# A change to a kernel

A Trainium2 kernel in Tile. Each change is traced through the code before it is run; then its result is given, and at the end why.

## The inputs

From the reference program:

~~~python
D_MODEL = 2048
BATCH = 1
SEQ = 512
DEPTH = 2
N_MIXERS = 2
NORM_EPS = 1e-6
ATT_HEADS = 16
ATT_HEAD_DIM = 128
ATT_WIDTH = ATT_HEADS * ATT_HEAD_DIM
IDX_HEADS = 16
IDX_HEAD_DIM = 64
TOPK_MAX = 256
Q_BLOCK = 128
A_IN = 4 * ATT_WIDTH + IDX_HEADS * IDX_HEAD_DIM + IDX_HEAD_DIM + IDX_HEADS
REL_BUCKETS = 32
REL_MAX_DIST = 128
SSM_EXPAND = 2
SSM_INNER = SSM_EXPAND * D_MODEL
SSM_HEAD_DIM = 64
SSM_HEADS = SSM_INNER // SSM_HEAD_DIM
SSM_GROUPS = 8
SSM_STATE = 128
SSM_CONV = 4
SSM_CHUNK = 128
SSM_CONV_CH = SSM_INNER + 2 * SSM_GROUPS * SSM_STATE
B_IN = SSM_INNER + SSM_CONV_CH + SSM_HEADS
N_A_LAYERS = (DEPTH + N_MIXERS - 1) // N_MIXERS
N_B_LAYERS = DEPTH // N_MIXERS
kernel_name = "hybrid_dsa_ssd_interleaved"
_drawn_inputs = setup_inputs
def setup_inputs(seed: int = 0) -> dict:
    key = jax.random.key(seed)
    ks = jax.random.split(key, 16)
    f32 = jnp.float32
    x = jax.random.normal(ks[0], (BATCH, SEQ, D_MODEL), f32)
    norm_w = 1.0 + 0.02 * jax.random.normal(ks[1], (DEPTH, D_MODEL), f32)
    a_w_in = jax.random.normal(ks[2], (N_A_LAYERS, D_MODEL, A_IN), f32) * D_MODEL ** -0.5
    a_w_out = jax.random.normal(ks[3], (N_A_LAYERS, ATT_WIDTH, D_MODEL), f32) * ATT_WIDTH ** -0.5
    rel_bias = 0.5 * jax.random.normal(ks[4], (REL_BUCKETS, ATT_HEADS), f32)
    b_w_in = jax.random.normal(ks[5], (N_B_LAYERS, D_MODEL, B_IN), f32) * D_MODEL ** -0.5
    b_conv_w = jax.random.normal(ks[6], (N_B_LAYERS, SSM_CONV, SSM_CONV_CH), f32) * SSM_CONV ** -0.5
    b_conv_b = 0.01 * jax.random.normal(ks[7], (N_B_LAYERS, SSM_CONV_CH), f32)
    dt0 = jnp.exp(jax.random.uniform(ks[8], (N_B_LAYERS, SSM_HEADS), f32,
                                     math.log(1e-3), math.log(1e-1)))
    b_dt_bias = dt0 + jnp.log(-jnp.expm1(-dt0))
    b_a_log = jnp.log(jax.random.uniform(ks[9], (N_B_LAYERS, SSM_HEADS), f32, 1.0, 16.0))
    b_d = 1.0 + 0.1 * jax.random.normal(ks[10], (N_B_LAYERS, SSM_HEADS), f32)
    b_norm_w = 1.0 + 0.02 * jax.random.normal(ks[11], (N_B_LAYERS, SSM_INNER), f32)
    b_w_out = jax.random.normal(ks[12], (N_B_LAYERS, SSM_INNER, D_MODEL), f32) * SSM_INNER ** -0.5
    final_norm_w = 1.0 + 0.02 * jax.random.normal(ks[13], (D_MODEL,), f32)
    return {"x": x, "norm_w": norm_w, "a_w_in": a_w_in, "a_w_out": a_w_out, "rel_bias": rel_bias,
            "b_w_in": b_w_in, "b_conv_w": b_conv_w, "b_conv_b": b_conv_b, "b_dt_bias": b_dt_bias,
            "b_a_log": b_a_log, "b_d": b_d, "b_norm_w": b_norm_w, "b_w_out": b_w_out,
            "final_norm_w": final_norm_w}
def setup_inputs(seed=0):
    import zlib
    import numpy as np
    out = dict(_drawn_inputs(seed))
    spreads = {}
    factors = {'b_conv_b': 5.589, 'b_norm_w': 4.043, 'final_norm_w': 2.774}
    for name, (base, spread) in spreads.items():
        noise = np.random.default_rng([zlib.crc32(name.encode()), seed]).standard_normal(out[name].shape)
        drawn = base * np.exp(spread * noise) if base else spread * noise
        out[name] = __import__('jax').numpy.asarray(drawn.astype(out[name].dtype))
    for name, factor in factors.items():
        out[name] = (out[name] * factor).astype(out[name].dtype)
    return out
~~~

## The kernel

This version passes the check below. Parts that the changes do not touch are left out, as marked.

~~~python
import math
from contextlib import ExitStack
import numpy as np
import concourse.bass as bass
import concourse.tile as tile
from concourse import mybir
from concourse._compat import with_exitstack
F32 = mybir.dt.float32
F32R = mybir.dt.float32r
AF = mybir.ActivationFunctionType
ALU = mybir.AluOpType
AX = mybir.AxisListType.X
P = 128
S = 512
D = 2048
KD = D // P
NB = S // P
HA = 16
HI = 64
TOPK = 128
EPS = 1e-6
INNER = 4096
KI = INNER // P
HB = 64
G = 8
STATE = 128
LEAD = 3
HOP = 2
WARM = 10
NEG = -1e30
FILL = -1e37
GONE = -3e38
C_NW0, C_NW1, C_FW, C_BNW, C_CW, C_CB, C_D = 0, 16, 32, 48, 80, 272, 320
NCOLS = 352
# ... lines 35 to 51 left out
):
    nc = tc.nc
    ve, sc, te, gp, sy = nc.vector, nc.scalar, nc.tensor, nc.gpsimd, nc.sync
    const = ctx.enter_context(tc.tile_pool(name="const", bufs=1))
    raw_pool = ctx.enter_context(tc.tile_pool(name="raw", bufs=3))
    slots = ctx.enter_context(tc.tile_pool(name="slots", bufs=86))
    small = ctx.enter_context(tc.tile_pool(name="small", bufs=24))
    banks = ctx.enter_context(tc.tile_pool(name="banks", bufs=4, space=bass.MemoryType.PSUM))
    dram = ctx.enter_context(tc.tile_pool(name="dram", bufs=1, space=bass.MemoryType.DRAM))
    ctx.enter_context(tc.manual_schedule())
    def T(name, dt=F32):
        return slots.tile([P, S], dt, tag="u", name=name)
    def SM(name, n=4):
        return small.tile([P, 4], F32, tag="sm", name=name)[:, :n]
    def PS(name):
        return banks.tile([P, S], F32, tag="s", name=name)
    def PS2(name):
        return late_banks[0].tile([P, 2, S], F32, tag="y", name=name)
    early_banks = [ExitStack()]
    early_banks.append(early_banks[0].enter_context(
        tc.tile_pool(name="banks_a", bufs=4, space=bass.MemoryType.PSUM)))
    late_banks = []
    def PSA(name):
        return early_banks[1].tile([P, S], F32, tag="a", name=name)
    def change_banks():
        early_banks[0].close()
        late_banks.append(ctx.enter_context(tc.tile_pool(name="banks_b", bufs=2, space=bass.MemoryType.PSUM)))
    def f(ap):
        return ap.bitcast(F32)
    def mul(out, a, b):
        ve.tensor_tensor(out=out, in0=a, in1=b, op=ALU.mult)
    def add(out, a, b):
        ve.tensor_tensor(out=out, in0=a, in1=b, op=ALU.add)
    def sub(out, a, b):
        ve.tensor_tensor(out=out, in0=a, in1=b, op=ALU.subtract)
    def split(hi, lo, src):
        sc.copy(out=hi, in_=src)
        yield HOP
        sub(lo, src, f(hi))
    def split_scaled(name, src, col):
        hi, lo = T(name + "h", F32R), T(name + "l", F32R)
        sc.activation(out=hi, in_=src, func=AF.Copy, scale=col)
        yield HOP
        ve.scalar_tensor_tensor(out=lo, in0=src, scalar=col, in1=f(hi), op0=ALU.mult, op1=ALU.subtract)
        return hi, lo
    ones = const.tile([P, P], F32, name="ones")
    ve.memset(ones, 1.0)
    warm = PS("warm")
    for _ in range(WARM):
        te.matmul(warm[:, :P], ones, ones, start=True, stop=True)
    def keep_warm(n):
        w = PS("warm")
        for _ in range(n):
            te.matmul(w[:, :P], ones, ones, start=True, stop=True)
    cols = const.tile([P, NCOLS], F32, name="cols")
    heads = const.tile([HB, 2], F32, name="heads")
    nw0 = const.tile([P, KD], F32, name="nw0")
    sy.dma_start(out=nw0, in_=cols_in[:, C_NW0:C_NW1])
    def cols_load():
        sy.dma_start(out=cols, in_=cols_in)
    def scale_cols():
        ve.tensor_scalar(out=cols[:, C_CW:C_D], in0=cols[:, C_CW:C_D], scalar1=0.5, scalar2=None, op0=ALU.mult)
    def col(base, k):
        if base == C_NW0:
            return nw0[:, k : k + 1]
        return cols[:, base + k : base + k + 1]
    ident = const.tile([P, P], F32, name="ident")
    tri = const.tile([P, P], F32, name="tri")
    cmax = const.tile([P, P], F32, name="cmax")
    m0 = const.tile([P, P], F32, name="m0")
    ve.memset(cmax, 3e38)
    ve.memset(m0, 0.0)
    gp.affine_select(out=ident, in_=ones, pattern=[[1, P]], compare_op=ALU.is_equal, fill=0.0,
                     base=0, channel_multiplier=-1)
    gp.affine_select(out=tri, in_=ones, pattern=[[1, P]], compare_op=ALU.is_ge, fill=0.0,
                     base=0, channel_multiplier=-1)
    gp.affine_select(out=cmax, in_=cmax, pattern=[[-1, P]], compare_op=ALU.is_ge, fill=FILL,
                     base=0, channel_multiplier=1)
    gp.affine_select(out=m0, in_=m0, pattern=[[-1, P]], compare_op=ALU.is_ge, fill=NEG,
                     base=0, channel_multiplier=1)
    rbc = const.tile([P, S], F32, name="rbc")
    rcol = const.tile([P, 4], F32, name="rcol")
    sc.copy(out=rcol, in_=ones[:, :4])
    qscale = const.tile([P, 4], F32, name="qscale")
    iwc = const.tile([P, NB, HA], F32, name="iwc")
    dt_tok = const.tile([P, NB, HB], F32, name="dt_tok")
    aloc = const.tile([P, NB, HB], F32, name="aloc")
    dtd = const.tile([P, 2, HB], F32, name="dtd")
    negA = const.tile([HB, 1], F32, name="negA")
    threads = []
    now = [0]
    def spawn(gen, delay=1):
        threads.append([now[0] + delay, gen])
    def run(gen):
        if gen is not None:
            spawn(gen, 0)
            step_threads()
    def step_threads():
        for th in list(threads):
            while th[0] <= now[0]:
                try:
                    th[0] = now[0] + max(next(th[1]) or 1, 1)
                except StopIteration:
                    threads.remove(th)
                    break
    class Dense:
        def __init__(self, src, ncol, nk, operand, evac, t0=0, t1=S, packed=False, early=None,
                     order=None, keep=(), given=None, bank=None):
            self.bank = bank
            self.order = list(order or range(nk // 4))
            self.keep, self.given = keep, given
            self.src, self.ncol, self.nk, self.operand, self.evac = src, ncol, nk, operand, evac
            self.t0, self.t1, self.packed, self.early = t0, t1, packed, early
            self.raw = {}
            self.w = {}
        def load(self, c, eng=sy):
            r = raw_pool.tile([P, 16 * P], F32, tag="raw", name="raw")
            src = self.src if self.nk == 16 else self.src[c]
            eng.dma_start(out=r[:, : 16 * self.ncol], in_=src.rearrange("p k j -> p (k j)"))
            n = 4 * self.ncol
            for u in range(4):
                self.raw[4 * c + u] = r[:, u * n : (u + 1) * n]
        def split_hi(self, u):
            n = 4 * self.ncol
            if self.given and u in self.given.keep:
                return
            if self.packed:
                w = T("wp", F32R).rearrange("p (k j) -> p k j", k=4)
                self.w[u] = [w[:, :, : self.ncol], w[:, :, self.ncol : 2 * self.ncol], w[:, :, : 2 * self.ncol]]
            else:
                self.w[u] = [T(nm, F32R)[:, :n].rearrange("p (k j) -> p k j", k=4) for nm in ("wh", "wl")]
            sc.copy(out=self.w[u][0], in_=self.raw[u].rearrange("p (k j) -> p k j", k=4))
        def split_lo(self, u):
            if self.given and u in self.given.keep:
                return
            hi, lo = self.w[u][:2]
            sub(lo, self.raw.pop(u).rearrange("p (k j) -> p k j", k=4), f(hi))
        def mm(self, u, kk):
            first = u == self.order[0] and kk == 0
            if first:
                self.acc = self.bank() if self.bank else PS("acc")
            ts, m = slice(self.t0, self.t1), self.ncol
            out = self.acc[:, : self.t1 - self.t0]
            held = self.given.w if self.given and u in self.given.keep else self.w
            w = [a[:, kk] for a in held[u]]
            k = 4 * u + kk
            xh, xl = self.operand(k)
            last = u == self.order[-1] and kk == 3
            if self.packed:
                te.matmul(out[: 2 * m], w[2], xh[:, ts], start=first, stop=last, skip_group_check=True)
                te.matmul(out[:m], w[0], xl[:, ts], start=False, stop=last, skip_group_check=True)
            else:
                te.matmul(out[:m], w[0], xh[:, ts], start=first, stop=False)
                te.matmul(out[:m], w[0], xl[:, ts], start=False, stop=False)
                te.matmul(out[:m], w[1], xh[:, ts], start=False, stop=last)
            if kk == 3 and u not in self.keep:
                del held[u]
            if last:
                run(self.evac(out if self.packed else out[:m]))
    class TokenMajor:
        given, early = None, None
        def __init__(self, src, operand, evac):
            self.src, self.operand, self.evac, self.nk = src, operand, evac, 64
            self.raw, self.w = {}, {}
        def load(self, c, eng=sy):
            r = raw_pool.tile([P, 16 * P], F32, tag="raw", name="raw")
            eng.dma_start(out=r, in_=self.src[c].rearrange("p k j -> p (k j)"))
            for u in range(4):
                self.raw[4 * c + u] = r[:, u * S : (u + 1) * S]
        def split_hi(self, u):
            self.w[u] = [T("wh", F32R), T("wl", F32R)]
            sc.copy(out=self.w[u][0], in_=self.raw[u])
        def split_lo(self, u):
            sub(self.w[u][1], self.raw.pop(u), f(self.w[u][0]))
        def mm(self, u, b):
            if u == 0 and b == 0:
                self.acc = [PSA("vacc") for _ in range(NB)]
            wh, wl = self.w[u]
            xh, xl = self.operand(u)
            bs, out = slice(b * P, (b + 1) * P), self.acc[b]
            te.matmul(out, xh[:, bs], wh, start=u == 0, stop=False)
            te.matmul(out, xh[:, bs], wl, start=False, stop=False)
            te.matmul(out, xl[:, bs], wh, start=False, stop=u == 15)
            if b == NB - 1:
                del self.w[u]
            if u == 15:
                run(self.evac(out, b))
    class FourTiles:
        given, early, nk = None, True, 64
        def __init__(self, src, evacs, t0):
            self.src, self.evacs, self.t0 = src, evacs, t0
            self.raw, self.w = {}, {}
        def load(self, k):
            load_x(k)
            if k < 4:
                self.raw[k] = T("rawu").rearrange("p (t j) -> p t j", t=4)
                sy.dma_start(out=self.raw[k], in_=self.src[:4, :, k].rearrange("t p j -> p t j"))
            elif k % 4 == 0:
                r = raw_pool.tile([P, 16 * P], F32, tag="raw", name="raw").rearrange("p (t k j) -> p t k j", t=4, k=4)
                sy.dma_start(out=r, in_=self.src[:4, :, k : k + 4].rearrange("t p k j -> p t k j"))
                for i in range(4):
                    self.raw[k + i] = r[:, :, i]
        def split_hi(self, k):
            self.x = prep_x(k)
            next(self.x)
            self.w[k] = [T("wh", F32R), T("wl", F32R)]
            sc.copy(out=self.cut(self.w[k][0]), in_=self.raw[k])
        def split_lo(self, k):
            for _ in self.x:
                pass
            hi, lo = self.w[k]
            sub(self.cut(lo), self.raw.pop(k), f(self.cut(hi)))
        def cut(self, w):
            return w.rearrange("p (t j) -> p t j", t=4)
        def mm(self, k, t):
            if k == 0 and t == 0:
                self.acc = [PSA("acc4")[:, : S - self.t0] for _ in range(4)]
            wh, wl = [a[:, t * P : (t + 1) * P] for a in self.w[k]]
            xh, xl = [a[:, self.t0 :] for a in xhl[k]]
            te.matmul(self.acc[t], wh, xh, start=k == 0, stop=False)
            te.matmul(self.acc[t], wh, xl, start=False, stop=False)
            te.matmul(self.acc[t], wl, xh, start=False, stop=k == KD - 1)
            if t == 3:
                del self.w[k]
            if k == KD - 1:
                run(self.evacs[t](self.acc[t]))
    tiles = []
    units = []
    hooks = {}
    def dense(src, ncol, nk, operand, evac, **kw):
        d = Dense(src, ncol, nk, operand, evac, **kw)
        tiles.append(d)
        if d.early is None:
            for u in d.order:
                units.append((d, u))
        return d
    def at_unit(idx, fn):
        hooks.setdefault(idx, []).append(fn)
    def rms_chain(acc, count, want_cols, done):
        ss = PS("ss")
        for b in range(NB):
            te.matmul(ss[:, b : b + 1], acc[:, b * P : (b + 1) * P], ones[:, 0:1], start=True, stop=True)
        r = yield from rsqrt_cols(ss[:, :4], count)
        yield 4
        bc = PS("bc")
        for b in range(NB):
            te.matmul(bc[:, b * P : (b + 1) * P], r[:, b : b + 1].to_broadcast([P, P]), ident,
                      start=True, stop=True)
        ve.tensor_copy(out=rbc, in_=bc)
        if want_cols:
            ve.tensor_copy(out=rcol, in_=r)
        if done:
            done()
    def rsqrt_cols(ss, count):
        n = ss.shape[1]
        v, r, t = SM("v", n), SM("r", n), SM("t", n)
        ve.tensor_scalar(out=v, in0=ss, scalar1=1.0 / count, scalar2=EPS, op0=ALU.mult, op1=ALU.add)
        sc.activation(out=t, in_=v, func=AF.Sqrt)
        yield HOP
        ve.reciprocal(out=r, in_=t)
        mul(t, r, r)
        ve.scalar_tensor_tensor(out=t, in0=t, scalar=-0.5, in1=v, op0=ALU.mult, op1=ALU.mult)
        ve.scalar_tensor_tensor(out=r, in0=t, scalar=1.5, in1=r, op0=ALU.add, op1=ALU.mult)
        return r
    class SquareSum:
        def __init__(self):
            self.acc = None
        def push(self, x):
            q = T("sq")
            sc.activation(out=q, in_=x, func=AF.Square)
            yield HOP
            if self.acc is None:
                self.acc = q
            else:
                add(self.acc, self.acc, q)
    xf, xhl = {}, {}
    def load_x(k):
        xf[k] = T("x")
        sy.dma_start(out=xf[k], in_=xT[k])
    def prep_x(k):
        xhl[k] = yield from split_scaled("x", xf[k], col(C_NW0, k))
    opA = lambda k: xhl[k]
    sum0 = SquareSum()
    def square_x():
        for k in range(KD):
            yield from sum0.push(xf.pop(k))
            yield 1
        yield 4
        yield from rms_chain(sum0.acc, D, True, after_rms0)
    def after_rms0():
        ve.tensor_scalar(out=qscale, in0=rcol, scalar1=P ** -0.5, scalar2=None, op0=ALU.mult)
    bias_scr = dram.tile([HA, P * 385], F32, name="bias_scr")
    def bias_setup():
        rel, oh = T("rel"), T("oh")
        sy.dma_start(out=rel[:32, :HA], in_=rel_in)
        sy.dma_start(out=oh[:32, :384], in_=onehot_in)
        yield 16
        r = PS("r")
        te.matmul(r[:HA, :384], rel[:32, :HA], oh[:32, :384], start=True, stop=True)
        rs, c0 = T("rs"), SM("c0", 1)
        ve.tensor_copy(out=c0[:HA], in_=r[:HA, 0:1])
        ve.tensor_scalar(out=rs[:HA, :384], in0=r[:HA, :384], scalar1=c0[:HA], scalar2=None, op0=ALU.subtract)
        dst = bias_scr.rearrange("h (p m) -> h p m", m=385)[:, :, 0:384]
        for g in range(4):
            sy.dma_start(out=dst[:, 32 * g : 32 * g + 32], in_=rs[:HA, None, :384].to_broadcast([HA, 32, 384]))
            yield 24
    def bias_load(h):
        b = T("bias")
        src = bias_scr[h : h + 1, 127 : 127 + P * 384]
        src = src.rearrange("o (p m) -> (o p) m", m=384)[:, 0:256]
        sy.dma_start(out=b[:, :256], in_=src)
        return b[:, :256]
    iqhl = {}
    ikhl = []
    score = {}
    sel = {}
    def evac_iq(t):
        def go(ps):
            a, b = T("iqa", F32R), T("iqb", F32R)
            for q, h, l in ((a, slice(0, HI), slice(HI, P)), (b, slice(HI, P), slice(0, HI))):
                sc.copy(out=q[h, :384], in_=ps[h])
                yield HOP
                sub(q[l, :384], ps[h], f(q[h, :384]))
            iqhl[t] = (a, b)
        return go
    def evac_idx(ps):
        ik, iw = T("ik"), T("iw")
        mul(ik[:HI], ps[:HI], rbc[:HI])
        mul(iw[HI : HI + HA], ps[HI : HI + HA], rbc[HI : HI + HA])
        hi, la, lb = T("ikh", F32R), T("ikla", F32R), T("iklb", F32R)
        ve.memset(f(la[HI:]), 0.0)
        ve.memset(f(lb[:HI]), 0.0)
        yield 1
        yield from split(hi[:HI], la[:HI], ik[:HI])
        sy.dma_start(out=f(hi[HI:]), in_=f(hi[:HI]))
        sy.dma_start(out=f(lb[HI:]), in_=f(la[:HI]))
        ikhl.extend([hi, la, lb])
        spawn(index_thread(iw), 14)
    def index_thread(iw):
        pt = PS("iwt")
        for b in range(NB):
            te.transpose(pt[:, b * HA : (b + 1) * HA], iw[HI : HI + HA, b * P : (b + 1) * P],
                         ident[HI : HI + HA, HI : HI + HA])
        ve.tensor_tensor(out=iwc, in0=pt[:, : NB * HA].rearrange("p (b h) -> p b h", h=HA),
                         in1=rcol[:, :, None].to_broadcast([P, NB, HA]), op=ALU.mult)
        ve.tensor_scalar(out=iwc, in0=iwc, scalar1=(HA * HI) ** -0.5, scalar2=None, op0=ALU.mult)
        yield 1
        hi, *los = ikhl
        for i in range(1, NB):
            w = (i + 1) * P
            s = T("score")
            score[i] = s
            for h in range(HA):
                q = iqhl[h // 2][h % 2]
                qs = slice((i - 1) * P, i * P)
                ps = PS("dots") if h % 3 == 2 else PSA("dots")
                te.matmul(ps[:, :w], q[:, qs], hi[:, :w], start=True, stop=False)
                te.matmul(ps[:, :w], q[:, qs], los[h % 2][:, :w], start=False, stop=True)
# ... lines 410 to 424 left out
    def topk_thread(i, w):
        s = score.pop(i)
        for r in range(TOPK // 8):
            m8 = small.tile([P, 8], F32, tag="m8", name="m8")
            ve.max(out=m8, in_=s[:, :w])
            ve.match_replace(out=s[:, :w], in_to_replace=m8, in_values=s[:, :w], imm_value=GONE)
            yield i + 1
        ve.tensor_scalar(out=s[:, :w], in0=s[:, :w], scalar1=-2e38, scalar2=NEG, op0=ALU.is_gt, op1=ALU.mult)
        sel[i] = s
    silu_g, o_wait, og, oghl = {}, {}, {}, {}
    qhl, khl, vhl, bias_t = {}, {}, {}, {}
    def silu_from(ps, out):
        zr, t = T("zr"), T("th")
        ve.scalar_tensor_tensor(out=zr, in0=ps, scalar=0.5, in1=rbc, op0=ALU.mult, op1=ALU.mult)
        yield 1
        sc.activation(out=t, in_=zr, func=AF.Tanh)
        yield HOP
        ve.scalar_tensor_tensor(out=out, in0=t, scalar=1.0, in1=zr, op0=ALU.add, op1=ALU.mult)
    def evac_g(h):
        def go(ps):
            s = T("silug")
            yield from silu_from(ps, s)
            if h in o_wait:
                o = o_wait.pop(h)
                mul(o, o, s)
                og[h] = o
            else:
                silu_g[h] = s
        return go
    def evac_q(h):
        def go(ps):
            hi, lo = T("qh", F32R), T("ql", F32R)
            bias_t[h] = bias_load(h)
            yield from split(hi, lo, ps)
            qhl[h] = (hi, lo)
        return go
    def evac_k(h):
        def go(ps):
            kf, hi, lo = T("kf"), T("kh", F32R), T("kl", F32R)
            mul(kf, ps, rbc)
            yield 1
            yield from split(hi, lo, kf)
            k0 = T("k0", F32R)[:, : 2 * P]
            yield 1
            yield from split(k0[:, :P], k0[:, P:], kf[:, :P])
            khl[h] = (hi, lo, k0)
            spawn(head_thread(h), 3)
        return go
    def evac_v(grp):
        def go(ps, b):
            hi, lo = T("vh", F32R), T("vl", F32R)
            vhl[grp, b] = (hi, lo)
            sc.activation(out=hi, in_=ps, func=AF.Copy, scale=rcol[:, b : b + 1])
            yield HOP
            ve.scalar_tensor_tensor(out=lo, in0=ps, scalar=rcol[:, b : b + 1], in1=f(hi), op0=ALU.mult,
                                    op1=ALU.subtract)
        return go
    def head_thread(h):
# ... lines 483 to 485 left out
        la, lb, lc = T("la"), T("lb"), T("lc")
        prob = {3: la, 0: lb[:, :P], 2: lb[:, P:], 1: lc[:, : 2 * P]}
        for grp in ((3,), (2,), (1, 0)):
            ps = PS("sps")
            for i in grp:
                w = (i + 1) * P
                o = ps[:, :w]
                qs = slice(i * P, w)
                if i == 0:
                    te.matmul(ps[:, 256:], qh[:, qs], k0, start=False, stop=False, skip_group_check=True)
                    te.matmul(ps[:, 256 : 256 + P], ql[:, qs], k0[:, :P], start=False, stop=True, skip_group_check=True)
                    continue
                te.matmul(o, qh[:, qs], kh[:, :w], start=True, stop=False)
                te.matmul(o, qh[:, qs], kl[:, :w], start=False, stop=False)
                te.matmul(o, ql[:, qs], kh[:, :w], start=False, stop=True)
            yield 2
            for i in grp:
                w = (i + 1) * P
                o = ps[:, :w] if i else ps[:, 256 : 256 + P]
                l = prob[i]
                nm, sm = SM("nm", 1), SM("sm", 1)
                ve.scalar_tensor_tensor(out=l[:, :w], in0=o, scalar=qscale[:, i : i + 1],
                                        in1=(sel[i][:, :w] if i else m0), op0=ALU.mult, op1=ALU.add)
                if i == 0:
                    ve.scalar_tensor_tensor(out=l[:, :P], in0=ps[:, 256 + P :], scalar=qscale[:, :1], in1=l[:, :P],
                                            op0=ALU.mult, op1=ALU.add)
                if i:
                    add(l[:, w - 2 * P : w], l[:, w - 2 * P : w], bias)
                else:
                    add(l[:, :P], l[:, :P], bias[:, P:])
                yield 1
                ve.tensor_reduce(out=nm, in_=l[:, :w], op=ALU.max, axis=AX, negate=True)
                yield 1
                sc.activation(out=l[:, :w], in_=l[:, :w], func=AF.Exp, bias=nm, accum_out=sm)
                yield HOP
                ve.reciprocal(out=sm, in_=sm)
                ve.tensor_scalar(out=l[:, :w], in0=l[:, :w], scalar1=sm, scalar2=None, op0=ALU.mult)
            yield 1
        yield 2
        pt = {}
        for grp in ((2, 3), (1,), (0,)):
            ps = PS("ptp")
            n = 0
            hi, lo = T("pth", F32R), T("ptl", F32R)
            for j in grp:
                for i in range(j, NB):
                    te.transpose(ps[:, n + (i - j) * P : n + (i - j + 1) * P],
                                 prob[i][:, j * P : (j + 1) * P], ident)
                w = (NB - j) * P
                pt[j] = (hi[:, n : n + w], lo[:, n : n + w])
                n += w
            yield 2
            if 3 in grp:
                pt[3] = hi[:, 2 * P :]
                sc.copy(out=hi[:, :n], in_=ps[:, :n])
                yield HOP
                sub(lo[:, : 2 * P], ps[:, : 2 * P], f(hi[:, : 2 * P]))
                sub(hi[:, n:], ps[:, 2 * P : n], f(hi[:, 2 * P : n]))
            else:
                yield from split(hi[:, :n], lo[:, :n], ps[:, :n])
            yield 1
        yield 3
        o, o3 = PS("av"), PS("av3")
        for j in range(NB):
            hs = slice((h % 4) * P, (h % 4 + 1) * P)
            vh, vl = vhl[h // 4, j]
            if j == NB - 1:
                te.matmul(o3[:, : 2 * P], vh[:, hs], pt[j], start=True, stop=False)
                te.matmul(o3[:, :P], vl[:, hs], pt[j][:, :P], start=False, stop=True)
                if h % 4 == 3:
                    del vhl[h // 4, j]
                break
            ph, pl = pt[j]
            te.matmul(o[:, j * P :], vh[:, hs], ph, start=j == 0, stop=False, skip_group_check=True)
            te.matmul(o[:, j * P :], vh[:, hs], pl, start=False, stop=False, skip_group_check=True)
            te.matmul(o[:, j * P :], vl[:, hs], ph, start=False, stop=j == NB - 2, skip_group_check=True)
            if h % 4 == 3:
                del vhl[h // 4, j]
        res = T("og")
        yield 2
        t3 = T("t3")[:, : 2 * P]
        sc.copy(out=t3, in_=o3[:, : 2 * P])
        yield HOP
        add(t3[:, :P], t3[:, :P], t3[:, P:])
        add(o[:, 3 * P :], o[:, 3 * P :], t3[:, :P])
        if h in silu_g:
            mul(res, o, silu_g.pop(h))
            og[h] = res
        else:
            sc.copy(out=res, in_=o)
            o_wait[h] = res
    def og_convert_thread():
        for h in range(HA):
            while h not in og:
                yield 1
            x = og.pop(h)
            hi, lo = T("ogh", F32R), T("ogl", F32R)
            yield from split(hi, lo, x)
            oghl[h] = (hi, lo)
        sel.clear()
    x1_scr = dram.tile([KD, P, S], F32, name="x1_scr")
    xres, x1hl = {}, {}
    sum1 = SquareSum()
    def res_load(src, j):
        xres[j] = T("xres")
        sy.dma_start(out=xres[j], in_=src[j])
    def evac_oa(j):
        def go(ps):
            x1 = xres.pop(j)
            add(x1, x1, ps)
            sy.dma_start(out=x1_scr[j], in_=x1)
            if j + 2 < KD:
                res_load(xT, j + 2)
            if j < KD - 1:
                yield 1
            x1hl[j] = yield from split_scaled("x1", x1, col(C_NW1, j))
            yield from sum1.push(x1)
            if j == KD - 1:
# ... lines 604 to 606 left out
    r_scr = dram.tile([HB, 768], F32, name="r_scr")
    dt_ready = [False]
    def evac_dt(ps):
        H = slice(0, HB)
        v, v2 = T("dtv")[H], T("dtl")[H]
        sc.copy(out=v2, in_=ps[HB:])
# ... lines 613 to 616 left out
        ve.tensor_scalar(out=v, in0=v, scalar1=heads[:, 0:1], scalar2=None, op0=ALU.add)
        a, u, z, w, pz = T("a")[H], T("uu")[H], T("z")[H], T("w")[H], T("pz")[H]
        yield 1
        sc.activation(out=a, in_=v, func=AF.Abs)
        yield 1
        sc.activation(out=u, in_=a, func=AF.Exp, scale=-1.0)
        yield HOP
        ve.tensor_scalar(out=z, in0=u, scalar1=2.0, scalar2=None, op0=ALU.add)
# ... lines 625 to 631 left out
        ve.tensor_scalar(out=pz, in0=w, scalar1=1.0 / 15, scalar2=1.0 / 13, op0=ALU.mult, op1=ALU.add)
# ... lines 633 to 637 left out
        ve.tensor_scalar(out=v, in0=v, scalar1=0.0, scalar2=None, op0=ALU.max)
        yield 3
        dt = T("dt")[H]
        ve.scalar_tensor_tensor(out=dt, in0=pz, scalar=2.0, in1=v, op0=ALU.mult, op1=ALU.add)
        sc.activation(out=negA, in_=heads[:, 1:2], func=AF.Exp)
        yield HOP
        ve.tensor_scalar(out=negA, in0=negA, scalar1=-1.0, scalar2=None, op0=ALU.mult)
        ad, one = a, u
        ve.tensor_scalar(out=ad, in0=dt, scalar1=negA, scalar2=None, op0=ALU.mult)
# ... lines 647 to 657 left out
        for o, src in ((0, r0[:, : 2 * P]), (256, r2[:, : 2 * P]), (512, r1[:, :P]), (640, r3[:, :P])):
            sy.dma_start(out=r_scr[:, o : o + src.shape[1]], in_=src)
        yield 8
        pt = PS("dtp")
# ... lines 662 to 665 left out
        ve.tensor_copy(out=dt_tok, in_=pt[:, :256].rearrange("p (c h) -> p c h", h=HB))
        ve.tensor_copy(out=aloc, in_=pt[:, 256:].rearrange("p (c h) -> p c h", h=HB))
# ... lines 668 to 672 left out
        ve.tensor_tensor(out=dtd, in0=end[:, : 2 * HB].rearrange("p (c h) -> p c h", h=HB), in1=aloc[:, :2],
                         op=ALU.subtract)
        yield 1
        sc.activation(out=dtd, in_=dtd, func=AF.Exp)
        yield HOP
        ve.tensor_tensor(out=dtd, in0=dtd, in1=dt_tok[:, :2], op=ALU.mult)
# ... lines 679 to 686 left out
        sc.activation(out=hh, in_=rw, func=AF.Identity, scale=col(C_CW, 4 * ct + 3), bias=col(C_CB, ct))
# ... lines 688 to 693 left out
        sc.activation(out=t, in_=hh, func=AF.Tanh)
        yield HOP
        ve.scalar_tensor_tensor(out=out, in0=t, scalar=1.0, in1=hh, op0=ALU.add, op1=ALU.mult)
# ... lines 697 to 731 left out
        cut = lambda a: a.rearrange("p (e l) -> p e l", l=P)
        tri2 = tri[:, None, :].to_broadcast([P, 2, P])
        ve.tensor_tensor(out=cut(cba)[:, 0:4:2], in0=cut(pa)[:, 0:4:2], in1=tri2, op=ALU.mult)
        sc.copy(out=cut(cba)[:, 1:4:2], in_=cut(pa)[:, 1:4:2])
        cbl = T("cbl")
        sc.copy(out=cut(cbl)[:, :2], in_=cut(pb)[:, 1:4:2])
        yield 2
        add(cut(cbl)[:, :2], cut(cbl)[:, :2], cut(pb)[:, 0:4:2])
        ve.tensor_tensor(out=cut(cbb)[:, :2], in0=cut(cbl)[:, :2], in1=tri2, op=ALU.mult)
        yield 2
        pt = PS("bt")
# ... lines 743 to 749 left out
    def evac_x(p):
        def go(ps):
            v = T("xs")
            yield from conv_silu(ps, p, v)
            xs[p] = v
        return go
    def evac_z(p):
        def go(ps):
            v = T("zs")
            yield from silu_from(ps, v)
            zs[p] = v
            yield from try_yg(p)
        return go
    yg_scr = dram.tile([KI, P, S], F32, name="yg_scr")
    sum2 = SquareSum()
    SPILL = 24
    def try_yg(p):
        if p in zs and p in yy:
            y = yy.pop(p)
            mul(y, y, zs.pop(p))
            if p < SPILL:
                sy.dma_start(out=yg_scr[p], in_=y)
                yg[p] = None
            else:
                yg[p] = y
            yield 1
            yield from sum2.push(y)
    def bc_load(p):
        ts = []
        for m in range(3):
            t = T("bc")
            src = r_scr[2 * p : 2 * p + 2, 256 * m : 256 * (m + 1)]
            sy.dma_start(out=t.rearrange("p (e l) -> p e l", e=2), in_=src[None].to_broadcast([P, 2, 256]))
            ts.append(t)
        bcl[p] = ts
    heads2 = lambda a: a.rearrange("p (c e d) -> p c e d", e=2, d=64)
    xst, sth = {}, {}
    def xst_make(p):
        xst[p] = PS("xst")
        for c in range(NB):
            te.transpose(xst[p][:, c * P : (c + 1) * P], xs[p][:, c * P : (c + 1) * P], ident)
    def xdt_make(p, d2):
# ... lines 792 to 795 left out
        ps = xst.pop(p)
# ... lines 797 to 799 left out
        ve.tensor_tensor(out=heads2(v), in0=heads2(ps), in1=dt_tok[:, :, hs, None].to_broadcast([P, NB, 2, 64]),
                         op=ALU.mult)
        ve.tensor_tensor(out=heads2(d2), in0=heads2(ps[:, :256]),
                         in1=dtd[:, :, hs, None].to_broadcast([P, 2, 2, 64]), op=ALU.mult)
# ... lines 804 to 807 left out
        for c in range(2):
            sc.copy(out=parts[c][:, :, highs], in_=heads2(v)[:, c:4:2])
        yield HOP
        for c in range(2):
            sub(parts[c][:, :, lows], heads2(v)[:, c:4:2], f(parts[c][:, :, highs]))
        xdt[p] = st
    def pairs_thread(p):
# ... lines 815 to 818 left out
        hi, lo = T("xd2h", F32R), T("xd2l", F32R)
        yield from split(hi, lo, d2)
        yield 10
        st = PS("st")[:, :256]
        blk = lambda a, s: a.rearrange("p (e c d) -> p c e d", e=2, c=2)[:, s]
        for s in range(2):
            ss = slice(s * P, (s + 1) * P)
            te.matmul(st, bth[:, ss], blk(hi, s), start=s == 0, stop=False)
            te.matmul(st, bth[:, ss], blk(lo, s), start=False, stop=False)
            te.matmul(st, btl[:, ss], blk(hi, s), start=False, stop=s == 1)
        sh, sl = T("sth", F32R)[:, :256], T("stl", F32R)[:, :256]
        yield 2
        yield from split(sh, sl, st)
        sth[p] = (sh, sl, ch, cl)
    def yoff_make(p):
        sh, sl, ch, cl = sth.pop(p)
        yo = PS("yo")
        for e in range(2):
            o, es = yo[:, 256 * e : 256 * e + 256], slice(e * P, (e + 1) * P)
            te.matmul(o, sh[:, es], ch[:, 256:], start=True, stop=False)
            te.matmul(o, sh[:, es], cl[:, 256:], start=False, stop=False)
            te.matmul(o, sl[:, es], ch[:, 256:], start=False, stop=True)
        return yo
    BLOCK = (0, 2, None)
    def m_make(p, m):
# ... lines 844 to 846 left out
        if m == 1:
            ex = T("ex")[:, :256]
            for e in range(2):
                r = slice(64 * e, 64 * e + 64)
                sc.activation(out=ex[r], in_=t3[r, e], func=AF.Exp)
            decay[p] = ex
            yield 1
        for e in range(2):
            parts = ((0, 256, BLOCK[m]),) if m < 2 else ((0, P, 1), (P, 256, 3))
            for a, b, s in parts:
                sc.activation(out=t3[:, e, a:b], in_=t3[:, e, a:b], func=AF.Relu, scale=-1.0,
                              bias=aloc[:, s, 2 * p + e : 2 * p + e + 1])
            yield 1
        sc.activation(out=t, in_=t, func=AF.Exp, scale=-1.0)
        yield HOP
        ve.tensor_tensor(out=t3, in0=t3, in1=cb[:, None, :].to_broadcast([P, 2, 256]), op=ALU.mult)
        yield 1
        if m < 2:
            hi, lo = T("mh", F32R), T("ml", F32R)
            yield from split(hi, lo, t)
        else:
            hi, lo = T("m0", F32R), T("m1", F32R)
            cut = lambda a: a.rearrange("p (c x l) -> p c x l", c=2, x=2)
            src = t.rearrange("p (e c l) -> p e c l", e=2, c=2)
            for e, a in enumerate((hi, lo)):
                sc.copy(out=cut(a)[:, :, 0], in_=src[:, e])
            yield HOP
            for e, a in enumerate((hi, lo)):
                sub(cut(a)[:, :, 1], src[:, e], f(cut(a)[:, :, 0]))
        yield 8
        while m_next[0] != (p, m) or (m == 2 and p % 2 == 0 and p not in sth):
            yield 1
        yield from m_mul(p, m, hi, lo)
    m_tiles = {}
    m_next = [(0, 0)]
    def m_mul(p, m, hi, lo):
        m_next[0] = (p, m + 1) if m < 2 else (p + 1, 0)
        m_tiles.setdefault(p, []).append((hi, lo))
        if m == 2:
            tiles_m = m_tiles.pop(p)
            yo = yoff_make(p) if p % 2 == 0 else None
            ys = [PS2("y") for _ in range(2)]
            stat = lambda s, n: xdt[p][s % 2][:, 256 * (s // 2) + P * n : 256 * (s // 2) + P * (n + 1)]
            for c in range(2):
                for e in range(2):
                    y, es = ys[e][:, c], slice(256 * e, 256 * e + 256)
                    for n, m_part in enumerate(tiles_m[c]):
                        te.matmul(y[:, :256], stat(2 * c, e), m_part[:, es], start=n == 0, stop=False,
                                  skip_group_check=True)
            for c in range(2):
                for e in range(2):
                    te.matmul(ys[e][:, c, P : 3 * P], stat(2 * c + 1, e), tiles_m[2][e][:, 256 * c : 256 * c + 256],
                              start=False, stop=True, skip_group_check=True)
            if p + 2 < KI and p + 2 in xs:
                xst_make(p + 2)
            v = T("yy")
            if yo is not None:
                yield 2
                t = T("yo")
                sc.copy(out=t, in_=yo)
                for e in range(2):
                    yoff[p + e] = t[:, 256 * e : 256 * e + 256]
            x = xs.pop(p)
            late = slice(256, 512)
            t = yoff.pop(p)
            mul(t, t, decay.pop(p))
            yield 2
            cut = lambda a: a.rearrange("p (c l) -> p c l", c=2)
            for e in range(2):
                r, q = slice(64 * e, 64 * e + 64), slice(64 - 64 * e, 128 - 64 * e)
                ve.scalar_tensor_tensor(out=cut(v[r]), in0=cut(x[r]), scalar=col(C_D, p)[r], in1=ys[e][r, :, :256],
                                        op0=ALU.mult, op1=ALU.add)
                yield 1
                add(cut(v[r]), cut(v[r]), ys[e][q, :, :256])
                yield 1
                add(cut(v[r])[:, :, P:], cut(v[r])[:, :, P:], ys[e][r, :, 256 : 3 * P])
            add(v[:, late], v[:, late], t)
            yield 1
            yy[p] = v
            xdt.pop(p)
            bcl.pop(p)
            yield from try_yg(p)
    PACE = 11
    def ssd_thread():
        while not dt_ready[0]:
            yield 1
        bc_load(0)
        due = 0
        for p in range(KI):
            if p % 2 == 0 and p not in started:
                while p + 1 not in xs or p // 4 not in state_in:
# ... lines 938 to 955 left out
    started = set()
    opO = lambda k: yghl[k]
    ygr = {}
    def yg_reload(p):
        if yg[p] is None:
            ygr[p] = T("ygr")
            sy.dma_start(out=ygr[p], in_=yg_scr[p])
        else:
            ygr[p] = yg[p]
    def yg_convert(p):
        yghl[p] = yield from split_scaled("yg", ygr.pop(p), col(C_BNW, p))
    x2 = {}
    sum3 = SquareSum()
    def residual_ob(t, ps, j, ts):
        mul(t, ps, rbc[:, ts])
        add(t, t, xres[j][:, ts])
    def evac_ob(j):
        def go(ps):
            t = half_of_two() if j >= KD - 5 else T("x2")
            residual_ob(t, ps, j, slice(0, S))
            del xres[j]
            if j + 2 < KD:
                res_load(x1_scr, j + 2)
            yield 1
            yield from sum3.push(t)
            sc.activation(out=t, in_=t, func=AF.Copy, scale=col(C_FW, j))
            x2[j] = t
        return go
# ... lines 984 to 1025 left out
    def mark():
        return len(units)
    both = []
    def half_of_two():
        if not both:
            a = PS2("acc2")
            both.extend([a[:, 0], a[:, 1]])
        return both.pop(0)
    first = FourTiles(wa, [evac_iq(t) for t in range(4)], P)
# ... lines 1035 to 1071 left out
    u_out_b = mark()
    for j in range(KD - 1):
        dense(wbo[j], P, 32, opO, evac_ob(j))
    first_half = dense(wbo[KD - 1], P, 32, opO, evac_last(0), t1=256, keep=(4, 5, 6, 7))
    dense(wbo[KD - 1], P, 32, opO, evac_last(1), t0=256, order=range(7, -1, -1), given=first_half)
    u_end = mark()
    at_unit(36, lambda: spawn(bias_setup(), 0))
    at_unit(13, lambda: spawn(square_x(), 0))
    at_unit(u_fill_a, lambda: spawn(og_convert_thread(), 0))
    at_unit(u_out_a - 2, lambda: [res_load(xT, j) for j in range(2)])
    at_unit(u_b - 16, change_banks)
    at_unit(u_b - 4, lambda: sy.dma_start(out=heads, in_=heads_in))
    at_unit(u_b, lambda: spawn(ssd_thread(), 1))
    EARLY = 18
    def convert_thread():
# ... lines 1087 to 1090 left out
        for p in range(KI):
# ... lines 1092 to 1099 left out
            if p < EARLY:
                yield 4
            else:
                yield 1
    at_unit(u_out_b - 24, lambda: spawn(convert_thread(), 0))
    at_unit(u_out_b + 5, lambda: spawn(rms_chain(sum2.acc, INNER, False, x1hl.clear), 0))
    at_unit(u_out_b + 1, lambda: [res_load(x1_scr, j) for j in range(2)])
    chunks = [(d, c) for d in tiles if d.early is None for c in range(1 if d.given else d.nk // 16)]
    nxt_chunk = [0]
    def load_next(eng=sy):
        if nxt_chunk[0] < len(chunks):
            d, c = chunks[nxt_chunk[0]]
            d.load(c, eng)
            nxt_chunk[0] += 1
    def split_now(i):
        d, u = units[i]
        d.split_hi(u)
        d.split_lo(u)
    for k in range(KD):
        first.load(k)
        if k == 11:
            cols_load()
    for _ in range(3):
        load_next()
    for i in range(LEAD):
        split_now(i)
    at_unit(20, scale_cols)
    for i in range(u_end):
        j = i + LEAD
        for kk in range(4):
            now[0] = 4 * i + kk
            if j < u_end and kk == 0:
                units[j][0].split_hi(units[j][1])
            if j < u_end and kk == 2:
# ... lines 1134 to 1145 left out
def _rel_onehot():
    n = np.maximum(255 - np.arange(384), 0)
    nf = np.maximum(n, 1).astype(np.float32)
    large = 16 + (np.log(nf / np.float32(16)) / np.float32(math.log(8.0)) * np.float32(16)).astype(np.int32)
    bucket = np.where(n < 16, n, np.minimum(large, 31))
    return (bucket[None, :] == np.arange(32)[:, None]).astype(np.float32)
def _tiled(w):
    k, n = w.shape
    return np.ascontiguousarray(w.reshape(k // P, P, n // P, P).transpose(2, 1, 0, 3))
def _cols(v):
    return np.ascontiguousarray(v.reshape(-1, P).T)
def kernel(**inputs):
# ... lines 1158 to 1163 left out
    a = v["a_w_in"][0]
    w = HA * P
    qk = _np.stack([a[:, i * w : (i + 1) * w].reshape(D, HA, P) for i in range(2)], axis=2)
    main = _np.concatenate([a[:, 4 * w : 4 * w + 1024], a[:, 3 * w : 4 * w], qk.reshape(D, 2 * w)], axis=1)
    wv = a[:, 2 * w : 3 * w].reshape(4, 4, P, 4, S)
# ... lines 1169 to 1191 left out
    args = [nc.dram_tensor(n, x.shape, _mybir.dt.from_np(x.dtype), kind="ExternalInput").ap()
            for n, x in arrays.items()]
    args.append(nc.dram_tensor("out_0_dram", (KD, P, S), F32, kind="ExternalOutput").ap())
# ... lines 1195 to 1200 left out
~~~

## The check

Each version is built for the chip and then run in the instruction-level simulator with its race detector on. The run must end, and the outputs must be finite and agree with the reference within bounds. A version can fail by a data race, a semaphore race, a deadlock, NaN or inf, wrong values, a read of memory that it has not written, or a refusal by the build. The simulator fills memory that was never written with NaN and refuses most reads of bytes that still belong to an earlier tile. Tile gives a tile its slot at its first write; tiles of one tag take their slots in the order in which the code first writes them, while other ready work may be reordered; a deadlock over slots is found when the kernel is built.

## Change 1, to the kernel above

~~~diff
--- before.py
+++ after.py
@@ -106,7 +106,7 @@
     cols = const.tile([P, NCOLS], F32, name="cols")
     heads = const.tile([HB, 2], F32, name="heads")
     nw0 = const.tile([P, KD], F32, name="nw0")
-    sy.dma_start(out=nw0, in_=cols_in[:, C_NW0:C_NW1])
+    sc.dma_start(out=nw0, in_=cols_in[:, C_NW0:C_NW1])
     def cols_load():
         sy.dma_start(out=cols, in_=cols_in)
     def scale_cols():
@@ -131,7 +131,7 @@
                      base=0, channel_multiplier=1)
     rbc = const.tile([P, S], F32, name="rbc")
     rcol = const.tile([P, 4], F32, name="rcol")
-    sc.copy(out=rcol, in_=ones[:, :4])
+    ones_r = const.tile([P, P], F32R, name="ones_r")
     qscale = const.tile([P, 4], F32, name="qscale")
     iwc = const.tile([P, NB, HA], F32, name="iwc")
     dt_tok = const.tile([P, NB, HB], F32, name="dt_tok")
@@ -245,7 +245,7 @@
             load_x(k)
             if k < 4:
                 self.raw[k] = T("rawu").rearrange("p (t j) -> p t j", t=4)
-                sy.dma_start(out=self.raw[k], in_=self.src[:4, :, k].rearrange("t p j -> p t j"))
+                sc.dma_start(out=self.raw[k], in_=self.src[:4, :, k].rearrange("t p j -> p t j"))
             elif k % 4 == 0:
                 r = raw_pool.tile([P, 16 * P], F32, tag="raw", name="raw").rearrange("p (t k j) -> p t k j", t=4, k=4)
                 sy.dma_start(out=r, in_=self.src[:4, :, k : k + 4].rearrange("t p k j -> p t k j"))
@@ -292,11 +292,15 @@
         for b in range(NB):
             te.matmul(ss[:, b : b + 1], acc[:, b * P : (b + 1) * P], ones[:, 0:1], start=True, stop=True)
         r = yield from rsqrt_cols(ss[:, :4], count)
-        yield 4
+        dg, dh, dl = T("dg"), T("dgh", F32R), T("dgl", F32R)
+        ve.tensor_tensor(out=dg.rearrange("p (b j) -> p b j", j=P), in0=ident[:, None, :].to_broadcast([P, NB, P]),
+                         in1=r[:, :, None].to_broadcast([P, NB, P]), op=ALU.mult)
+        yield 1
+        yield from split(dh, dl, dg)
+        yield 1
         bc = PS("bc")
-        for b in range(NB):
-            te.matmul(bc[:, b * P : (b + 1) * P], r[:, b : b + 1].to_broadcast([P, P]), ident,
-                      start=True, stop=True)
+        te.matmul(bc, ones_r, dh, start=True, stop=False)
+        te.matmul(bc, ones_r, dl, start=False, stop=True)
         ve.tensor_copy(out=rbc, in_=bc)
         if want_cols:
             ve.tensor_copy(out=rcol, in_=r)
@@ -346,8 +350,14 @@
         sy.dma_start(out=rel[:32, :HA], in_=rel_in)
         sy.dma_start(out=oh[:32, :384], in_=onehot_in)
         yield 16
+        relh, rell, ohr = T("relh", F32R)[:32, :HA], T("rell", F32R)[:32, :HA], T("ohr", F32R)[:32, :384]
+        sc.copy(out=ones_r, in_=ones)
+        sc.copy(out=ohr, in_=oh[:32, :384])
+        yield from split(relh, rell, rel[:32, :HA])
+        yield 1
         r = PS("r")
-        te.matmul(r[:HA, :384], rel[:32, :HA], oh[:32, :384], start=True, stop=True)
+        te.matmul(r[:HA, :384], relh, ohr, start=True, stop=False)
+        te.matmul(r[:HA, :384], rell, ohr, start=False, stop=True)
         rs, c0 = T("rs"), SM("c0", 1)
         ve.tensor_copy(out=c0[:HA], in_=r[:HA, 0:1])
         ve.tensor_scalar(out=rs[:HA, :384], in0=r[:HA, :384], scalar1=c0[:HA], scalar2=None, op0=ALU.subtract)
@@ -523,27 +533,31 @@
             yield 1
         yield 2
         pt = {}
-        for grp in ((2, 3), (1,), (0,)):
-            ps = PS("ptp")
-            n = 0
-            hi, lo = T("pth", F32R), T("ptl", F32R)
-            for j in grp:
-                for i in range(j, NB):
-                    te.transpose(ps[:, n + (i - j) * P : n + (i - j + 1) * P],
-                                 prob[i][:, j * P : (j + 1) * P], ident)
-                w = (NB - j) * P
-                pt[j] = (hi[:, n : n + w], lo[:, n : n + w])
-                n += w
+        for run_of in (((2, 3), (1,)), ((0,),)):
+            done = []
+            for grp in run_of:
+                ps = PS("ptp")
+                n = 0
+                hi, lo = T("pth", F32R), T("ptl", F32R)
+                for j in grp:
+                    for i in range(j, NB):
+                        te.transpose(ps[:, n + (i - j) * P : n + (i - j + 1) * P],
+                                     prob[i][:, j * P : (j + 1) * P], ident)
+                    w = (NB - j) * P
+                    pt[j] = (hi[:, n : n + w], lo[:, n : n + w])
+                    n += w
+                done.append((grp, ps, n, hi, lo))
             yield 2
-            if 3 in grp:
-                pt[3] = hi[:, 2 * P :]
-                sc.copy(out=hi[:, :n], in_=ps[:, :n])
-                yield HOP
-                sub(lo[:, : 2 * P], ps[:, : 2 * P], f(hi[:, : 2 * P]))
-                sub(hi[:, n:], ps[:, 2 * P : n], f(hi[:, 2 * P : n]))
-            else:
-                yield from split(hi[:, :n], lo[:, :n], ps[:, :n])
-            yield 1
+            for grp, ps, n, hi, lo in done:
+                if 3 in grp:
+                    pt[3] = hi[:, 2 * P :]
+                    sc.copy(out=hi[:, :n], in_=ps[:, :n])
+                    yield HOP
+                    sub(lo[:, : 2 * P], ps[:, : 2 * P], f(hi[:, : 2 * P]))
+                    sub(hi[:, n:], ps[:, 2 * P : n], f(hi[:, 2 * P : n]))
+                else:
+                    yield from split(hi[:, :n], lo[:, :n], ps[:, :n])
+                yield 1
         yield 3
         o, o3 = PS("av"), PS("av3")
         for j in range(NB):
@@ -861,18 +875,15 @@
         yield HOP
         ve.tensor_tensor(out=t3, in0=t3, in1=cb[:, None, :].to_broadcast([P, 2, 256]), op=ALU.mult)
         yield 1
-        if m < 2:
-            hi, lo = T("mh", F32R), T("ml", F32R)
-            yield from split(hi, lo, t)
-        else:
-            hi, lo = T("m0", F32R), T("m1", F32R)
-            cut = lambda a: a.rearrange("p (c x l) -> p c x l", c=2, x=2)
-            src = t.rearrange("p (e c l) -> p e c l", e=2, c=2)
-            for e, a in enumerate((hi, lo)):
-                sc.copy(out=cut(a)[:, :, 0], in_=src[:, e])
-            yield HOP
-            for e, a in enumerate((hi, lo)):
-                sub(cut(a)[:, :, 1], src[:, e], f(cut(a)[:, :, 0]))
+        hi, lo = T("m0", F32R), T("m1", F32R)
+        n = 1 if m < 2 else 2
+        cut = lambda a: a.rearrange("p (c x l) -> p c x l", c=n, x=2)
+        src = t.rearrange("p (e c l) -> p e c l", e=2, c=n)
+        for e, a in enumerate((hi, lo)):
+            sc.copy(out=cut(a)[:, :, 0], in_=src[:, e])
+        yield HOP
+        for e, a in enumerate((hi, lo)):
+            sub(cut(a)[:, :, 1], src[:, e], f(cut(a)[:, :, 0]))
         yield 8
         while m_next[0] != (p, m) or (m == 2 and p % 2 == 0 and p not in sth):
             yield 1
@@ -889,13 +900,12 @@
             stat = lambda s, n: xdt[p][s % 2][:, 256 * (s // 2) + P * n : 256 * (s // 2) + P * (n + 1)]
             for c in range(2):
                 for e in range(2):
-                    y, es = ys[e][:, c], slice(256 * e, 256 * e + 256)
-                    for n, m_part in enumerate(tiles_m[c]):
-                        te.matmul(y[:, :256], stat(2 * c, e), m_part[:, es], start=n == 0, stop=False,
-                                  skip_group_check=True)
+                    te.matmul(ys[e][:, c], stat(2 * c, e), tiles_m[c][e], start=True, stop=False, skip_group_check=True)
             for c in range(2):
                 for e in range(2):
-                    te.matmul(ys[e][:, c, P : 3 * P], stat(2 * c + 1, e), tiles_m[2][e][:, 256 * c : 256 * c + 256],
+                    small = ys[e][:, c].rearrange("p (x l) -> p x l", x=2)[:, :, P:]
+                    te.matmul(small, stat(2 * c + 1, e),
+                              tiles_m[2][e][:, 256 * c : 256 * c + 256].rearrange("p (x l) -> p x l", x=2),
                               start=False, stop=True, skip_group_check=True)
             if p + 2 < KI and p + 2 in xs:
                 xst_make(p + 2)
@@ -919,7 +929,7 @@
                 yield 1
                 add(cut(v[r]), cut(v[r]), ys[e][q, :, :256])
                 yield 1
-                add(cut(v[r])[:, :, P:], cut(v[r])[:, :, P:], ys[e][r, :, 256 : 3 * P])
+                add(cut(v[r]), cut(v[r]), ys[e][r, :, 256:])
             add(v[:, late], v[:, late], t)
             yield 1
             yy[p] = v
@@ -1115,7 +1125,9 @@
         d, u = units[i]
         d.split_hi(u)
         d.split_lo(u)
-    for k in range(KD):
+    first.load(0)
+    sc.copy(out=rcol, in_=ones[:, :4])
+    for k in range(1, KD):
         first.load(k)
         if k == 11:
             cols_load()
~~~

### Trace

1. The diff, hunk by hunk.
- `nw0` load: queue moves from `sy` to `sc`.
- The `rcol` initial copy leaves its place. A const tile `ones_r`, [128,128] F32R (512 B per partition), is declared there.
- `FourTiles.load`, k < 4: the `rawu` load moves to the `sc` queue.
- `rms_chain`: three `u` slots (`dg`, `dh`, `dl`) and two matmuls with `ones_r` into a whole `s` bank replace four transposing matmuls.
- `bias_setup`: `relh`, `rell`, `ohr` in `u` slots, the copy into `ones_r`, and two F32R matmuls into `r`.
- `head_thread`: groups (2,3) and (1) take both `ptp` banks before either is split.
- `m_make`: one layout for all m, hi and lo side by side per head.
- `m_mul`: four 512-column matmuls, then four strided 2x128 ones, and a full-width final add.
- Prologue: `first.load(0)`, then the `rcol` copy, then k = 1..15.

2. `nw0` and `rawu` on the ACT queue. Both are plain copies of equal dtype. The Trainium skill's DMA page allows those from ACT as HWDGE. Each destination is still written by one DMA, under the same name, before `split_scaled` and `sc.copy(out=self.cut(...))` read it, and Tile places the completion waits. `rcol` is still written in the prologue, ahead of `after_rms0`. These close.

3. New name `ones_r`: who writes it? `ones_r = const.tile(...)` writes nothing. The only line that does is `sc.copy(out=ones_r, in_=ones)` in `bias_setup`, after `yield 16`. The omitted lines are unchanged and cannot write a name that the old code lacked. Its readers are `te.matmul(bc, ones_r, dh, ...)` and the one after it in `rms_chain`. Which is traced first?

4. Writer by hand. `at_unit(36, lambda: spawn(bias_setup(), 0))` gives tick 4*36 = 144 by `now[0] = 4 * i + kk`. The two DMAs are issued, then `yield 16` sets the thread to tick 160. `ones_r` is therefore written at tick 160 or later.

5. Reader by hand. `at_unit(13, lambda: spawn(square_x(), 0))` gives tick 52. Each k costs `yield HOP` (2) in `push` plus `yield 1`, so 3 ticks.
- k = 0: starts at 52, next at 55.
- k = 8: starts at 76.
- k = 15: starts at 97, loop ends at 100.
- `yield 4`: 104, where the `ss` matmuls are traced.
- `rsqrt_cols` yields HOP: 106, where `dg` is built.
- `yield 1`: 107. `split` writes `dh` and yields HOP: 109, where `dl` is written.
- `yield 1`: 110, and the two `bc` matmuls are traced.

The read is traced at tick 110, unit 27, which is 50 ticks before the write and 34 before `bias_setup` is even spawned.

6. Can the stepping in the omitted part of the main loop overturn this? The call of `step_threads` there is not printed. A step on every kk fits `now[0]` being set on every kk. If threads moved only once a unit, the 38 yields of `square_x` and its chain would push `bc` to about unit 51, behind the write. However, `evac_idx` and `evac_g` read `rbc`, and the iq tiles need only 16 units for `first` and 16 for the other four tiles. Evacuations that read `rbc` would then plausibly fall near unit 36, and the passing code must have written `rbc` by then. That supports the per-kk step and `rbc` ahead of `bias_setup`, though the order of the tiles is in omitted lines.

7. What does the early read meet? Tile tracks dependencies by access history, so a later write cannot be a source for a read traced before it. It becomes a write-after-read behind the matmul. The 512 B of `ones_r` hold nothing that the kernel wrote at that point. The simulator has NaN there. The matmul product would carry NaN into `bc`, then `ve.tensor_copy(out=rbc, in_=bc)`, but the read itself comes first.

8. `rms_chain` arithmetic apart from that: `dg[p, b, j] = ident[p, j] * r[p, b]`, and summing over p with ones gives r[j, b] at column 128b+j. The old form gave the same. `dh`+`dl` fills all 512 columns, 2 KiB, one bank. The values are right once `ones_r` is ones.

9. `bias_setup`: `ohr` is 0 or 1, exact in F32R, and `relh`+`rell` split `rel`. K = 32, output 16x384, start then stop in one bank. Writers precede both matmuls. No fault.

10. `m_make`, m = 0: n = 1, so `src` is (e 2, c 1, l 256) and `hi` gets e = 0 as [hi 256 | lo 256], `lo` gets e = 1. m = 2: n = 2, l = 128, per c a [hi | lo] pair as before. All 512 columns are written in each tile.

11. `m_mul`: `ys[e][:, c]` is 512 columns, one bank, `start=True`. The second set goes to 128:256 and 384:512 with `start=False`. The first matmul has set `has_written` for these columns, so by the PSUM page of the Trainium skill they accumulate. hi lands on hi, lo on lo. The readers take `[r, :, :256]`, `[q, :, :256]` and `[r, :, 256:]`, which is hi*hi, low*hi and hi*lo. The output pattern stays inside one bank. Local `small` shadows the pool only inside `m_mul`, where no `SM` call stands. This is clean.

12. `head_thread`: two `ptp` banks are now live together out of four of tag `s`, with a Dense `acc` among the others. Could the fifth tile wait on a reader that waits on it? The splits run on ACT and DVE after `yield 2`. Other threads' claims in that window depend on omitted lines, so this stays an unproved risk. It would also come long after tick 110.

13. Weighing. The bank pressure is only possible. The `ones_r` order follows from printed hooks and yields, with just the stepping rate unseen, and is met first, in the first norm chain. The forecast is a failure by reading memory that nothing has written, ahead of the NaN that would then spread through `rbc`.

Verdict before the run: it reads memory that it has not written, or goes out of bounds (chance of passing: 8 in 100).

### Result

The version read memory that it had not written, or went out of bounds.

~~~text
RuntimeError: Attempt to read data for sbuf tensor ones_r_110 (id: 16) accessed memory that's uninitialized
~~~

## Trying a fix

Steps 3 to 5 of the trace found this fault. The `ones_r_110` of the message is the const tile `ones_r`: its read by `te.matmul(bc, ones_r, dh, ...)` is traced at tick 110, while `sc.copy(out=ones_r, in_=ones)` is traced no earlier than tick 160.

~~~diff
--- before.py
+++ after.py
@@ -352,5 +352,4 @@
         yield 16
         relh, rell, ohr = T("relh", F32R)[:32, :HA], T("rell", F32R)[:32, :HA], T("ohr", F32R)[:32, :384]
-        sc.copy(out=ones_r, in_=ones)
         sc.copy(out=ohr, in_=oh[:32, :384])
         yield from split(relh, rell, rel[:32, :HA])
@@ -1128,4 +1127,5 @@
     first.load(0)
     sc.copy(out=rcol, in_=ones[:, :4])
+    sc.copy(out=ones_r, in_=ones)
     for k in range(1, KD):
         first.load(k)
~~~

The copy now stands in the prologue, after the memset of `ones` and ahead of every unit, so all `rms_chain` matmuls depend on a traced write of all 128 columns. No slot or byte is added. The other new tiles have writers before their readers. What remains is the risk hidden by the first fault: two `ptp` banks held together out of four of tag `s`, which could deadlock with omitted claims. Passing is likelier than not. Chance of passing: 82 in 100.

The patched version passed the check.

The run confirms that `ones_r` is now written before its first read, and it shows no slot deadlock with the two live `ptp` banks; the patched version was not run on a chip. The first fault had not hidden that risk: a deadlock over slots is found when the kernel is built, and the first version had been built before the simulator refused its read. The patch cures the fault and gives up no part of the change. It moves one copy on the same engine, out of `bias_setup` into the prologue. The top of `square_x`, before its loop, would also do. Both hunks were tested together.

## Why change 1 failed

The rule comes from the message and the check: most reads, this matmul's among them, need an earlier write in trace order. A later copy becomes a write after the read and cannot supply it. Before the change the broadcast in `rms_chain` multiplied by `ident`, written in the setup.

A chip would be harmed too, by the code (not run): the matmul would take whatever bytes stood there, and `rbc`, which scales keys, gates and index values, would be wrong.

The trace in hindsight. The forecast was right, by the true cause. Steps 3 to 5 decided it, and their count holds.

Step 6 is false in "the 38 yields of `square_x` and its chain": there are 32 + 1 + 1 + 1 + 1 + 1 = 37, so a step once a unit would give about unit 50, not "about unit 51". Step 6 also rested on left-out lines for the stepping rate and the tile order; the message confirms the order it inferred.

Step 12's bank doubt rested on left-out lines. The patched version keeps the two live `ptp` banks and passes, so no deadlock arises there. Steps 12 and 13 are false in ranking that deadlock behind the read because it "would also come long after tick 110": the build reports a deadlock over slots before the simulator makes any read, wherever in the trace the claims stand.

To carry over. When a change adds a tile whose writer and readers sit in different threads, count the ticks of the writer and of every reader, and confirm that the write is traced before the first read.
